# A change to a kernel

A Trainium2 kernel in Tile for eight cores. Each change is traced through the code before it is run; then its result is given, and at the end why.

## The inputs

From the reference program:

~~~python
D_MODEL = 1024
BATCH = 1
SEQ = 1024
DEPTH = 1
N_MIXERS = 2
N_HGRN = (DEPTH + N_MIXERS - 1) // N_MIXERS
N_CONV = DEPTH // N_MIXERS
HGRN_EXPAND = 128
HGRN_HEADS = D_MODEL // HGRN_EXPAND
HGRN_DK = HGRN_EXPAND
HGRN_FDIM = HGRN_HEADS * HGRN_DK
HGRN_DV = D_MODEL // HGRN_HEADS
HGRN_CHUNK = 64
CONV_WIDTH = 31
FFN_CONV_WIDTH = 3
D_FF = 2816
N_MOD = 6
EPS = 1e-6
kernel_name = "hybrid_hgrn2_conformer_convffn_adaln"
_drawn_inputs = setup_float32
def setup_float32(seed: int = 0) -> dict:
    key = jax.random.key(0)
    ks = jax.random.split(key, 24)
    D, F = D_MODEL, D_FF
    nrm = lambda k, shape, s: jax.random.normal(k, shape, jnp.float32) * s
    return {
        "x": nrm(ks[0], (BATCH, SEQ, D), 1.0),
        "c": nrm(ks[1], (BATCH, D), 1.0),
        "ada_w": nrm(ks[2], (DEPTH, D, N_MOD * D), 0.5 * D ** -0.5),
        "ada_b": nrm(ks[3], (DEPTH, N_MOD * D), 0.02),
        "pre_mix_g": 1.0 + nrm(ks[4], (DEPTH, D), 0.02),
        "post_mix_g": 1.0 + nrm(ks[5], (DEPTH, D), 0.02),
        "pre_ffn_g": 1.0 + nrm(ks[6], (DEPTH, D), 0.02),
        "post_ffn_g": 1.0 + nrm(ks[7], (DEPTH, D), 0.02),
        "hgrn_w_in": nrm(ks[8], (N_HGRN, D, 2 * HGRN_FDIM + 2 * D), D ** -0.5),
        "hgrn_lb_logits": nrm(ks[9], (DEPTH + 1, HGRN_FDIM), 1.0),
        "hgrn_gnorm_g": 1.0 + nrm(ks[10], (N_HGRN, HGRN_DV), 0.02),
        "hgrn_w_out": nrm(ks[11], (N_HGRN, D, D), D ** -0.5),
        "conv_w_in": nrm(ks[12], (N_CONV, D, 2 * D), D ** -0.5),
        "conv_b_in": nrm(ks[13], (N_CONV, 2 * D), 0.02),
        "conv_dw_w": nrm(ks[14], (N_CONV, CONV_WIDTH, D), CONV_WIDTH ** -0.5),
        "conv_dw_b": nrm(ks[15], (N_CONV, D), 0.02),
        "conv_ln_g": 1.0 + nrm(ks[16], (N_CONV, D), 0.02),
        "conv_ln_b": nrm(ks[17], (N_CONV, D), 0.02),
        "conv_w_out": nrm(ks[18], (N_CONV, D, D), D ** -0.5),
        "conv_b_out": nrm(ks[19], (N_CONV, D), 0.02),
        "ffn_w_up": nrm(ks[20], (DEPTH, D, 2 * F), D ** -0.5),
        "ffn_dw_w": nrm(ks[21], (DEPTH, FFN_CONV_WIDTH, 2 * F), FFN_CONV_WIDTH ** -0.5),
        "ffn_dw_b": nrm(ks[22], (DEPTH, 2 * F), 0.02),
        "ffn_w_down": nrm(ks[23], (DEPTH, F, D), F ** -0.5),
    }
def setup_float32(seed=0):
    import zlib
    import numpy as np
    out = dict(_drawn_inputs(seed))
    spreads = {}
    factors = {'pre_mix_g': 7.453,
     'post_mix_g': 8.0,
     'pre_ffn_g': 20.739,
     'post_ffn_g': 34.09,
     'hgrn_gnorm_g': 8.0,
     'ffn_dw_b': 21.505}
    for name, (base, spread) in spreads.items():
        noise = np.random.default_rng([zlib.crc32(name.encode()), seed]).standard_normal(out[name].shape)
        drawn = base * np.exp(spread * noise) if base else spread * noise
        out[name] = __import__('jax').numpy.asarray(drawn.astype(out[name].dtype))
    for name, factor in factors.items():
        out[name] = (out[name] * factor).astype(out[name].dtype)
    return out
def setup_inputs():
    return {k: jnp.asarray(v).astype(jnp.bfloat16) for k, v in setup_float32(0).items()}
~~~

## The kernel

This version passes the check below.

~~~python
from concourse import mybir
import concourse.bass as bass
from concourse.libnrt import PhysicalAddress, get_dma_mask_from_physical
from concourse.replica_groups import logical_to_physical_core_id
dt = mybir.dt
BF, F32 = dt.bfloat16, dt.float32
ACT = mybir.ActivationFunctionType
ALU = mybir.AluOpType
EPS = 1e-6
GROUP = [list(range(8))]
def input_shard_spec():
    return {}
def bc(ap, axis, n):
    ap = ap.unsqueeze(axis)
    shape = list(ap.shape)
    shape[axis] = n
    return ap.to_broadcast(shape)
def kernel(tc, ins, outs):
    nc = tc.nc
    v, s, g, t, sp = nc.vector, nc.scalar, nc.gpsimd, nc.tensor, nc.sync
    x = ins["x"][0]
    ada = ins["ada_w"][0]
    w_in = ins["hgrn_w_in"][0]
    wu_d = ins["ffn_w_up"][0]
    wd_d = ins["ffn_w_down"][0]
    out = outs[0][0]
    act = s.activation
    pid = sp.partition_id()
    pid_v = v.partition_id()
    pid_s = s.partition_id()
    P = tc.sbuf_pool(name="P", bufs=1)
    p = P.__enter__()
    PS = tc.psum_pool(name="PS", bufs=1)
    ps = PS.__enter__()
    M = tc.sbuf_pool(name="M", bufs=1)
    m = M.__enter__()
    def pst(shape, dty, name, tag):
        return ps.tile(shape, dty, name=name, tag=tag, bufs={"pj": 3, "kv": 2}.get(tag, 1))
    def dep(inst, prev, cls):
        tc.add_manual_dep(inst.ins, prev.ins.name, mybir.DependencyInfo(cls, mybir.DependencyReason.DATA), reason="order")
        return inst
    def after(inst, prev):
        return dep(inst, prev, mybir.DependencyClass.NoSync)
    dma_chain = []
    def wload(dst, src, gate=None, depth=2):
        d = sp.dma_start(out=dst, in_=src)
        if gate is not None:
            dep(d, gate, mybir.DependencyClass.Sync)
        elif len(dma_chain) >= depth:
            dep(d, dma_chain[-depth], mybir.DependencyClass.Sync)
        if dma_chain:
            after(d, dma_chain[-1])
        dma_chain.append(d)
    NLE = "natural_log_exp_and_others"
    tab0 = s.preload_act_table_set(NLE)
    xr = m.tile([128, 1024], BF, name="xr")
    xh = m.tile([32, 1024], BF, name="xh")
    xn = m.tile([128, 1024], BF, name="xn")
    xnT = [m.tile([128, 4, 128], BF, name=f"xnT{i}") for i in range(2)]
    for h in range(2):
        sp.dma_start(out=xr[h * 64 : (h + 1) * 64, :], in_=x[bass.ds(pid * 64 + h * 512, 64), :])
    crow = p.tile([1, 128], BF, name="crow")
    sp.dma_start(out=crow[:], in_=ins["c"][0][bass.ds(pid * 128, 128)].unsqueeze(0))
    adaA = m.tile([128, 2048], BF, name="adaA")
    sp.dma_start(out=adaA[:], in_=ada[bass.ds(pid * 128, 128), 0:2048])
    adaB = m.tile([128, 4096], BF, name="adaB")
    w4 = [m.tile([128, 8, 128], BF, name=f"w4_{n}") for n in range(4)]
    def w4src(n):
        return w_in[:, bass.ds(pid * 128 + n * 1024, 128)].rearrange("(k p) c -> p k c", p=128)
    rowA = p.tile([112, 128], BF, name="rowA")
    rowB = p.tile([88, 128], BF, name="rowB")
    rowC = p.tile([59, 128], BF, name="rowC")
    dww = ins["ffn_dw_w"][0]
    def rows(dst, lo, src, eng):
        n = src.shape[0] // 128
        eng.dma_start(out=dst[lo : lo + n, :], in_=src.rearrange("(k p) -> k p", p=128))
    sp.dma_start(out=rowC[57:59, :], in_=ins["hgrn_lb_logits"][:, bass.ds(pid * 128, 128)])
    sp.dma_start(out=w4[1][:], in_=w4src(1))
    sp.dma_start(out=w4[0][:], in_=w4src(0))
    ident = p.tile([128, 128], BF, name="ident")
    v.memset(ident[:], 1.0)
    g.affine_select(out=ident[:], in_=ident[:], pattern=[[-1, 128]], compare_op=ALU.is_equal, fill=0.0, base=0, channel_multiplier=1)
    rows(rowC, 0, ins["ada_b"][0], g)
    rows(rowC, 48, ins["pre_mix_g"][0], g)
    rows(rowC, 56, ins["hgrn_gnorm_g"][0], g)
    g.dma_start(out=xh[:], in_=x.rearrange("(b t) d -> b t d", t=64)[:, 62:64, :])
    rows(rowA, 0, ins["post_mix_g"][0], g)
    rows(rowA, 8, ins["pre_ffn_g"][0], g)
    rows(rowA, 16, ins["post_ffn_g"][0], g)
    rows(rowA, 24, ins["ffn_dw_b"][0], g)
    rows(rowA, 68, dww[2], g)
    rows(rowB, 0, dww[0], g)
    rows(rowB, 44, dww[1], g)
    hT = [m.tile([128, 8, 4, 2, 64], BF, name=f"hT{i}") for i in range(2)]
    def tl(name, dty=BF, shape=(128, 512)):
        return m.tile(list(shape), dty, name=name, bufs=2)
    th = [tl("th", F32) for _ in range(2)]
    lf = [tl("lf", F32) for _ in range(2)]
    epst = p.tile([128, 1], F32, name="epst")
    v.memset(epst[:], EPS)
    one1 = p.tile([1, 1], BF, name="one1")
    v.memset(one1[:], 1.0)
    ones = p.tile([128, 128], BF, name="ones")
    v.memset(ones[:], 1.0)
    mhalf = p.tile([128, 4], F32, name="mhalf")
    v.memset(mhalf[:], -0.5)
    hmask = p.tile([128, 16], BF, name="hmask")
    v.memset(hmask[:], 1.0)
    v.memset(hmask[:, 0:2], 0.0)
    MS = tc.manual_schedule(engines={mybir.EngineType.PE})
    MS.__enter__()
    cps = pst([128, 1], F32, "cps", "tp")
    t.matmul(cps[:], crow[:], one1[:], start=True, stop=True)
    cT = p.tile([128, 2], F32, name="cT")
    v.tensor_copy(cT[:, 0:1], cps[:])
    v.tensor_scalar(cT[:, 1:2], cps[:], -80.0, None, ALU.max)
    ce = p.tile([128, 1], F32, name="ce")
    after(act(ce[:], cT[:, 1:2], ACT.Exp, scale=-1.0), tab0)
    v.tensor_scalar(ce[:], ce[:], 1.0, None, ALU.add)
    v.reciprocal(ce[:], ce[:])
    cond = p.tile([128, 1], BF, name="cond")
    v.tensor_mul(cond[:], cT[:, 0:1], ce[:])
    def matvec(adat, nj, name, tag="tp", prev=None):
        mp = pst([128, nj], F32, name + "ps", tag)
        for j in range(nj):
            a = t.matmul(mp[:, j : j + 1], adat[:, j * 128 : (j + 1) * 128], cond[:], start=True, stop=True)
            if prev is not None and j == 0:
                after(a, prev)
        mine = p.tile([128, nj], F32, name=name)
        v.tensor_copy(mine[:], mp[:])
        return mine, p.tile([128, 8, nj], F32, name=name + "e")
    m1, m1e = matvec(adaA, 16, "mod1")
    ssx = m.tile([128, 3], F32, name="ssx")
    jx = xn
    after(act(jx[:, 0:512], xr[:, 0:512], ACT.Square, accum_out=ssx[:, 0:1]), tab0)
    v.scalar_tensor_tensor(jx[:, 512:1024], xr[:, 512:1024], 1.0, xr[:, 512:1024], ALU.mult, ALU.mult, accum_out=ssx[:, 1:2])
    v.tensor_add(ssx[:, 2:3], ssx[:, 0:1], ssx[:, 1:2])
    act(ssx[:, 2:3], ssx[:, 2:3], ACT.Ln, bias=epst[:], scale=1.0 / 1024)
    act(ssx[:, 2:3], ssx[:, 2:3], ACT.Exp, scale=-0.5)
    v.tensor_scalar(xn[:], xr[:], ssx[:, 2:3], None, ALU.mult)
    xnp = pst([128, 8, 128], BF, "xnp", "pj")
    for k in range(8):
        lastT = t.transpose(xnp[:, k, :], xn[:, k * 128 : (k + 1) * 128], ident[:])
    v.tensor_copy(xnT[0][:], xnp[:, 0:4, :])
    s.copy(xnT[1][:], xnp[:, 4:8, :])
    def modsum(every, nj, off, name):
        mod = p.tile([128, nj], F32, name=name + "s")
        v.tensor_reduce(mod[:], every[:].rearrange("p r j -> p j r"), mybir.AxisListType.X, ALU.add)
        v.tensor_add(mod[:], mod[:], pC[:, off : off + nj])
        return mod
    def bcast(cc, dst, srct, sem):
        return cc.remote_dma_broadcast_einops(dst, srct, remote_sem=sem, repeat="R p f -> S p R f")
    hTf = [hT[i][:].rearrange("p r k h t -> p r (k h t)") for i in range(2)]
    with tc.collective(replica_groups=GROUP, shared_outs=[m1e[:], hT[0][:], hT[1][:]], sems=3, stream="ag") as cc:
        n0 = bcast(cc, m1e[:], m1[:], cc.sems[0])
        n1 = bcast(cc, hTf[0], xnT[0][:].rearrange("p k t -> p (k t)"), cc.sems[1])
        n2 = bcast(cc, hTf[1], xnT[1][:].rearrange("p k t -> p (k t)"), cc.sems[2])
        cc.wait_inc(cc.sems[0], n0, acquire=[m1e[:]])
        cc.wait_inc(cc.sems[1], n1, acquire=[hT[0][:]])
        cc.wait_inc(cc.sems[2], n2, acquire=[hT[1][:]])
    pC = p.tile([128, 59], F32, name="pC")
    tpc = pst([128, 59], BF, "tpc", "tp")
    t.transpose(tpc[:], rowC[:], ident[0:59, 0:59])
    v.tensor_copy(pC[:], tpc[:])
    xT = [p.tile([128, 8, 66], BF, name=f"xT{h}") for h in range(2)]
    xp = pst([128, 8, 128], BF, "xp", "op")
    for k in range(8):
        (t.transpose(xp[:, k, :], xr[:, k * 128 : (k + 1) * 128], ident[:]))
    for h in range(2):
        s.copy(xT[h][:, :, 2:66], xp[:, :, h * 64 : (h + 1) * 64])
    def warmup(n, tag="op"):
        warm = pst([128, 512], F32, "warm", tag)
        for i in range(n):
            t.matmul(warm[:], ones[:], warm_rhs[0], start=True, stop=True)
    warm_rhs = [xr[:, 0:512]]
    warmup(4)
    mod1 = modsum(m1e, 16, 0, "mod1")
    G1 = p.tile([128, 8], F32, name="G1")
    v.scalar_tensor_tensor(G1[:], mod1[:, 8:16], 1.0, pC[:, 48:56], ALU.add, ALU.mult)
    sh1 = p.tile([128, 8], BF, name="sh1")
    v.tensor_copy(sh1[:], mod1[:, 0:8])
    pbias = [p.tile([128, 1], F32, name=f"pbias{n}") for n in range(4)]
    def prep(n):
        br = pst([128, 1], F32, "br", "tp" if n % 2 else "ao")
        for k in range(8):
            t.matmul(br[:], w4[n][:, k, :], sh1[:, k : k + 1], start=(k == 0), stop=(k == 7))
        if n == 1:
            v.tensor_scalar(pbias[n][:], br[:], 0.5, None, ALU.mult)
        else:
            v.tensor_copy(pbias[n][:], br[:])
        if n >= 3:
            return g.tensor_mul(w4[n][:], w4[n][:], bc(G1[:], 2, 128))
        for k in range(8):
            last = v.tensor_scalar(w4[n][:, k, :], w4[n][:, k, :], G1[:, k : k + 1], None, ALU.mult)
        return last
    gate = prep(1)
    gate0 = prep(0)
    wload(w4[2][:], w4src(2), gate=gate)
    wload(w4[3][:], w4src(3))
    wload(adaB[:], ada[bass.ds(pid * 128, 128), 2048:6144])
    wo = p.tile([128, 8, 1024], BF, name="wo", tag="wo")
    for k in range(0, 8, 2):
        wload(wo[:, k : k + 2, :], ins["hgrn_w_out"][0, k * 128 : (k + 2) * 128, :].rearrange("(k p) c -> p k c", p=128))
    wu0 = p.tile([128, 8, 2, 1408], BF, name="wu0")
    CG = [(0, 256), (256, 512), (512, 768), (768, 1024), (1024, 1408)]
    def load_wu(w, base):
        for lo, hi in CG:
            for ab in range(2):
                c0_ = ab * 2816 + base
                wload(w[:, :, ab, lo:hi], wu_d[:, c0_ + lo : c0_ + hi].rearrange("(k p) c -> p k c", p=128))
    wu0_pieces = [(ab, lo, hi) for lo, hi in CG for ab in range(2)]
    def wu0_load(n0, n1, gate=None):
        for i, (ab, lo, hi) in enumerate(wu0_pieces[n0:n1]):
            wload(
                wu0[:, :, ab, lo:hi],
                wu_d[:, ab * 2816 + lo : ab * 2816 + hi].rearrange("(k p) c -> p k c", p=128),
                gate=gate if i == 0 else None,
            )
    wu0_load(0, 5)
    amask = m.tile([128, 128], BF, name="amask")
    smask = m.tile([128, 512], BF, name="smask")
    atm = [m.tile([128, 4, 128], BF, name=f"atm{h}") for h in range(2)]
    kis = [[m.tile([128, 8, 64], BF, name=f"ki{h}_{i}") for i in range(1, 4)] for h in range(2)]
    send = [m.tile([128, 8, 66], BF, name=f"send{h}") for h in range(2)]
    sel = p.tile([16, 8, 128], BF, name="sel")
    Brow = p.tile([128, 1024], F32, name="Brow")
    g.memset(amask[:], 1.0)
    g.affine_select(out=amask[:], in_=amask[:], pattern=[[1, 128]], compare_op=ALU.is_ge, fill=0.0, base=0, channel_multiplier=-1)
    g.affine_select(out=amask[:, 64:128], in_=amask[:, 64:128], pattern=[[0, 64]], compare_op=ALU.is_ge, fill=0.0, base=-64, channel_multiplier=1)
    g.memset(smask[:], 1.0)
    g.memset(smask[:].rearrange("p (c l) -> p c l", l=64)[:, :, 0:1], 0.0)
    for h in range(2):
        g.memset(atm[h][:], 0.0)
        for i in range(2):
            g.memset(kis[h][i][:], 0.0)
    g.memset(send[0][:, 0, 0:2], 0.0)
    g.memset(sel[:], 1.0)
    g.affine_select(out=sel[:], in_=sel[:], pattern=[[-2, 8], [0, 128]], compare_op=ALU.is_ge, fill=0.0, base=0, channel_multiplier=1)
    g.affine_select(out=sel[:], in_=sel[:], pattern=[[2, 8], [0, 128]], compare_op=ALU.is_ge, fill=0.0, base=1, channel_multiplier=-1)
    lb = p.tile([128, 4], F32, name="lb")
    after(v.tensor_sub(lb[:, 0:1], pC[:, 58:59], pC[:, 57:58]), gate)
    v.tensor_scalar(lb[:, 0:1], lb[:, 0:1], 80.0, None, ALU.min)
    lastexp = act(lb[:, 0:1], lb[:, 0:1], ACT.Exp)
    v.tensor_scalar(lb[:, 0:1], lb[:, 0:1], 1.0, None, ALU.add)
    v.reciprocal(lb[:, 0:1], lb[:, 0:1])
    v.tensor_scalar(lb[:, 0:1], lb[:, 0:1], 4.54e-5, None, ALU.max)
    v.tensor_scalar(lb[:, 1:2], lb[:, 0:1], -0.5, 0.5, ALU.mult, ALU.add)
    v.tensor_scalar(lb[:, 2:3], lb[:, 0:1], 0.5, 0.5, ALU.mult, ALU.add)
    v.tensor_scalar(lb[:, 3:4], lb[:, 1:2], -1.0, None, ALU.mult)
    c1, c0, c1n = lb[:, 1:2], lb[:, 2:3], lb[:, 3:4]
    gn = p.tile([128, 1], F32, name="gn")
    v.tensor_copy(gn[:], pC[:, 56:57])
    vt = m.tile([128, 8, 128], BF, name="vt")
    S32 = []
    S16 = [m.tile([128, 4, 128], BF, name=f"S16_{i}", bufs=1) for i in range(4)]
    def proj_k(pp, n, h, k0):
        for k in range(k0, k0 + 4):
            t.matmul(pp[:], w4[n][:, k, :], hT[k // 4][:, :, k % 4, h, :], start=(k == 0), stop=(k == 7))
    def proj(n, h):
        pp = pst([128, 512], F32, "pj", "pj")
        proj_k(pp, n, h, 0)
        proj_k(pp, n, h, 4)
        return pp
    def vproj(h):
        pv = proj(2, h)
        vT = tl("qe")
        s.copy(vT[:], pv[:])
        return vT
    def vtrans(h, vT):
        vp = pst([128, 4, 128], BF, "vp", "tp")
        for b in range(4):
            t.transpose(vp[:, b, :], vT[:, b * 128 : (b + 1) * 128], ident[:])
        v.tensor_copy(vt[:, 4 * h : 4 * h + 4, :], vp[:])
    pf = [pst([128, 512], F32, "pj", "pj") for h in range(2)]
    warmup(3)
    for h in range(2):
        proj_k(pf[h], 1, h, 0)
    xhp = pst([128, 8, 32], BF, "xhp", "op")
    for k in range(8):
        (t.transpose(xhp[:, k, :], xh[:, k * 128 : (k + 1) * 128], ident[0:32, 0:32]))
    xhs = p.tile([128, 8, 34], BF, name="xhs")
    v.memset(xhs[:, :, 0:2], 0.0)
    (v.tensor_copy(xhs[:, :, 2:34], xhp[:]))
    for h in range(2):
        (v.tensor_copy(xT[h][:, :, 0:2], xhs[:, :, bass.ds(pid_v * 2 + 16 * h, 2)]))
    hm = p.tile([128, 2], BF, name="hm")
    v.tensor_copy(hm[:], hmask[:, bass.ds(pid_v * 2, 2)])
    pA = p.tile([128, 112], F32, name="pA")
    pB = p.tile([128, 88], F32, name="pB")
    for src, dst, n in ((rowA, pA, 112), (rowB, pB, 88)):
        tp = pst([128, 112], BF, "rps", "kv")
        (t.transpose(tp[:, 0:n], src[:], ident[0:n, 0:n]))
        (v.tensor_copy(dst[:], tp[:, 0:n]))
    warmup(1)
    for h in range(2):
        proj_k(pf[h], 1, h, 4)
    T = {}
    offs = {1: 0, 2: 2, 3: 5}
    oR = [p.tile([128, 8, 66], BF, name=f"oR{h}") for h in range(2)]
    S32 = []
    def tanh(key, src):
        T[key] = tl("th" if key[0] == "f" else "thq", F32)
        return act(T[key][:], src[:], ACT.Tanh, scale=0.5, bias=pbias[1][:])
    def lnf(h):
        T["lf", h] = tl("lf", F32)
        act(T["lf", h][:], T["f", h][:], ACT.Ln, scale=c1, bias=c0)
    def kk(h):
        T["kk", h] = tl("kk")
        v.tensor_scalar(T["kk", h][:], T["f", h][:], c1n, c1, ALU.mult, ALU.add)
    def scan(h):
        T["b", h] = m.tile([128, 512], F32, name="bcum", bufs=3)
        v.tensor_tensor_scan(T["b", h][:], smask[:], T["lf", h][:], 0.0, ALU.mult, ALU.add)
    def esub(h):
        b16 = T["b", h][:].rearrange("p (c l) -> p c l", l=16)
        T["e", h] = tl("lf", F32)
        v.tensor_sub(T["e", h][:].rearrange("p (c l) -> p c l", l=16), b16, bc(b16[:, :, 7], 2, 16))
    def xfac(h):
        b4 = T["b", h][:].rearrange("p (c j l) -> p c j l", j=4, l=16)
        r = b4[:, :, :, 7]
        X = tl("X", F32, (128, 8, 18))
        for i in (1, 2, 3):
            v.tensor_sub(X[:, :, offs[i] : offs[i] + i + 1], bc(r[:, :, i], 2, i + 1), r[:, :, 0 : i + 1])
        v.tensor_copy(X[:, :, 9:13], r)
        v.tensor_sub(X[:, :, 13:17], bc(b4[:, :, 3, 15], 2, 4), r)
        v.tensor_copy(X[:, :, 17], b4[:, :, 3, 15])
        T["X", h] = X
    def exps(h):
        T["ke", h], T["E", h], T["qe", h] = tl("ke"), tl("E", F32, (128, 8, 18)), tl("qe")
        act(T["ke", h][:], T["e", h][:], ACT.Exp, scale=-1.0)
        act(T["E", h][:], T["X", h][:], ACT.Exp)
        act(T["qe", h][:], T["e", h][:], ACT.Exp)
    def silu(src, name, h):
        T[name, h] = tl(name)
        act(T[name, h][:], src[:], ACT.Silu, bias=pbias[0 if name == "qs" else 3][:])
    def v4(ap):
        return ap.rearrange("p (c j l) -> p c j l", j=4, l=16)
    def ktm(h):
        T["kt", h] = tl("kt")
        v.tensor_mul(T["kt", h][:], T["kk", h][:], T["ke", h][:])
    def kendm(h):
        T["kend", h] = tl("kend")
        v.tensor_mul(v4(T["kend", h][:]), v4(T["kt", h][:]), bc(T["E", h][:, :, 13:17], 3, 16))
    def qtm(h):
        T["qt", h] = tl("qt")
        v.tensor_mul(T["qt", h][:], T["qs", h][:], T["qe", h][:])
    def qim(h):
        T["qi", h] = tl("qi")
        g.tensor_mul(v4(T["qi", h][:]), v4(T["qt", h][:]), bc(T["E", h][:, :, 9:13], 3, 16))
    def kim(h, i, eng):
        eng.tensor_mul(
            kis[h][i - 1][:].rearrange("p c (j l) -> p c j l", l=16)[:, :, 0 : i + 1, :],
            v4(T["kt", h][:])[:, :, 0 : i + 1, :],
            bc(T["E", h][:, :, offs[i] : offs[i] + i + 1], 3, 16),
        )
    def vcopy(h, pv):
        T["vT", h] = tl("qe")
        act(T["vT", h][:], pv[:], ACT.Identity, bias=pbias[2][:])
    def vtr(h):
        vp = pst([128, 4, 128], BF, "vp", "tp")
        for b in range(4):
            t.transpose(vp[:, b, :], T["vT", h][:, b * 128 : (b + 1) * 128], ident[:])
        v.tensor_copy(vt[:, 4 * h : 4 * h + 4, :], vp[:])
    def kptr(h):
        kp = pst([128, 4, 128], BF, "kp", "tp")
        for b in range(4):
            t.transpose(kp[:, b, :], T["kend", h][:, b * 128 : (b + 1) * 128], ident[:])
        T["keT", h] = tl("keT", BF, (128, 4, 128))
        s.copy(T["keT", h][:], kp[:])
    def kvmm(h):
        T["kv", h] = []
        for half in range(2):
            kv = pst([128, 4, 128], F32, "kv", "kv")
            rows_ = slice(half * 64, half * 64 + 64)
            for b in range(4):
                t.matmul(kv[:, b, :], T["keT", h][rows_, b, :], vt[rows_, 4 * h + b, :], start=True, stop=True)
            T["kv", h].append(kv)
    def chain(h, q4):
        gi = 2 * h + q4
        S32.append(m.tile([128, 4, 128], F32, name="bcum", bufs=3))
        for c in range(4):
            cc_ = 4 * q4 + c
            kvc = T["kv", h][cc_ % 2][:, cc_ // 2, :]
            cur = S32[gi][:, c, :]
            if gi == 0 and c == 0:
                v.tensor_copy(cur, kvc)
            else:
                prev = S32[gi][:, c - 1, :] if c else S32[gi - 1][:, 3, :]
                v.scalar_tensor_tensor(cur, prev, T["E", h][:, cc_, 17:18], kvc, ALU.mult, ALU.add)
    def s16(h, q4):
        s.copy(S16[2 * h + q4][:], S32[2 * h + q4][:])
    def atmm(h):
        at = pst([128, 4, 2, 4, 16], F32, "at", "ao")
        qt5 = T["qt", h][:].rearrange("p (m c j l) -> p m c j l", c=2, j=4, l=16)
        for i in (0, 3, 2, 1):
            for b in range(4):
                lhs = T["kt", h][:, b * 128 : (b + 1) * 128] if i == 0 else kis[h][i - 1][:, 2 * b : 2 * b + 2, :].rearrange("p c l -> p (c l)")
                t.matmul(at[:, b, :, i, :], lhs, qt5[:, b, :, i, :], start=True, stop=True)
        T["at", h] = at
    def atcopy(h):
        v.copy_predicated(
            atm[h][:],
            bc(amask[:].bitcast(dt.uint16), 1, 4),
            T["at", h][:].rearrange("p m c j l -> p m (c j l)"),
        )
    def opmm(h):
        op = pst([128, 512], F32, "op", "op")
        T["op", h] = op
        for b in range(4):
            for half in range(2):
                c = 8 * h + 2 * b + half
                o_ = op[:, b * 128 + half * 64 : b * 128 + half * 64 + 64]
                t.matmul(o_, vt[:, 4 * h + b, :], atm[h][:, b, half * 64 : half * 64 + 64], start=True, stop=(c == 0))
                if c:
                    t.matmul(o_, S16[(c - 1) // 4][:, (c - 1) % 4, :], T["qi", h][:, (2 * b + half) * 64 : (2 * b + half) * 64 + 64], start=False, stop=True)
        T["osq", h] = tl("osq")
        act(T["osq", h][:], op[:], ACT.Square)
    def ogm(h):
        T["og", h] = tl("th", F32)
        v.scalar_tensor_tensor(T["og", h][:], T["op", h][:], gn[:], T["gs", h][:], ALU.mult, ALU.mult)
    def ssomm(h):
        T["sso", h] = pst([128, 4], F32, "sso", "ao")
        for b in range(4):
            t.matmul(T["sso", h][:, b : b + 1], T["osq", h][:, b * 128 : (b + 1) * 128], ones[:, 0:1], start=True, stop=True)
    def rsom(h):
        T["rsb", h] = rstd(T["sso", h], 128, 4, 1.0 / 128, "rso")
    def rsobc(h):
        T["rso", h] = pst([128, 512], F32, "rsq", "ao")
        for b in range(4):
            t.matmul(T["rso", h][:, b * 128 : (b + 1) * 128], bc(T["rsb", h][:, b], 1, 128), ident[:], start=True, stop=True)
    def sendm(h):
        v.tensor_mul(
            send[h][:, :, 2:66],
            T["og", h][:].rearrange("p (b l) -> p b l", l=64),
            T["rso", h][:].rearrange("p (b l) -> p b l", l=64),
        )
        T["sent", h] = v.tensor_copy(send[h][:, 1:8, 0:2], send[h][:, 0:7, 64:66])
        if h == 1:
            v.tensor_copy(send[1][:, 0, 0:2], send[0][:, 7, 64:66])
    def projh(n, h, part, pp=None):
        if part == 0:
            pp = pst([128, 512], F32, "pj", "pj")
        proj_k(pp, n, h, 4 * part)
        return pp
    def tab():
        s.preload_act_table_set(NLE)
    x1j = p.tile([128, 8, 2, 64], BF, name="x1j")
    h2 = [p.tile([128, 8, 66], BF, name=f"h2_{h}") for h in range(2)]
    def pt(name):
        return p.tile([128, 8, 66], BF, name=name, bufs=2)
    def colsum(sq, name):
        n = 66
        sp_ = pst([n, 1], F32, name + "p", "tp")
        for k in range(8):
            t.matmul(sp_[:], sq[:, k, :], ones[:, 0:1], start=(k == 0), stop=(k == 7))
        return rstd(sp_, n, 1, 1.0 / 1024, name)
    def rstd(sp_, n, w, scale, name):
        rs = p.tile([n, w], F32, name=name, bufs=2)
        v.tensor_scalar(rs[:], sp_[:], scale, EPS, ALU.mult, ALU.add)
        rsb = p.tile([n, w], BF, name=name + "b", bufs=2)
        g.tensor_tensor(rsb[:], rs[:], mhalf[0:n, 0:w], ALU.pow)
        return rsb
    def colbc(rsb, name):
        rp = pst([128, 66], F32, name + "q", "tp")
        t.matmul(rp[:], bc(rsb[:, 0], 1, 128), ident[0:66, 0:66], start=True, stop=True)
        return rp
    def ymm_pe(h, q, yps=None):
        yp = pst([128, 4, 66], F32, "yp", "pj")
        for i in range(4):
            mm = 4 * q + i
            for hh in range(8):
                t.matmul(yp[:, i, :], wo[:, hh, mm * 128 : (mm + 1) * 128], oR[h][:, hh, :], start=(hh == 0), stop=(hh == 7))
        if q:
            yps.append(yp)
        else:
            return pt("ysq"), pt("u"), [yp]
    def ysqm(ysq, yps, q):
        act(ysq[:, 4 * q : 4 * q + 4, :], yps[q][:], ACT.Square)
    def um(u, yps, q):
        v.tensor_mul(u[:, 4 * q : 4 * q + 4, :], yps[q][:], bc(A1[:, 4 * q : 4 * q + 4], 2, 66))
    def post_a(h, rs1, u):
        x1, xsq, xa = post_a1(h, rs1, u)
        post_a2(x1, xsq, xa)
        post_a3(x1, xa)
        return x1, xa, xsq
    def post_a1(h, rs1, u):
        x1, xsq, xa = pt("x1"), pt("xsq"), pt("ysq")
        v.tensor_mul(u[:], u[:], bc(rs1[:], 1, 8))
        v.tensor_add(x1[:], u[:], xT[h][:])
        return x1, xsq, xa
    def post_a2(x1, xsq, xa):
        act(xsq[:, 0:4, :], x1[:, 0:4, :], ACT.Square)
        v.tensor_mul(xsq[:, 4:8, :], x1[:, 4:8, :], x1[:, 4:8, :])
        v.tensor_mul(xa[:, 0:4], x1[:, 0:4], bc(A2[:, 0:4], 2, 66))
    def post_a3(x1, xa):
        g.tensor_mul(xa[:, 4:8], x1[:, 4:8], bc(A2[:, 4:8], 2, 66))
    def post_b(h, x1, xa, rs2):
        z = pt("u")
        v.tensor_mul(z[:], xa[:], bc(rs2[:], 1, 8))
        v.tensor_add(h2[h][:, 0:5, :], z[:, 0:5, :], bc(sh2[:, 0:5], 2, 66))
        g.tensor_add(h2[h][:, 5:8, :], z[:, 5:8, :], bc(sh2[:, 5:8], 2, 66))
        if h == 0:
            v.tensor_mul(h2[0][:, :, 0:2], h2[0][:, :, 0:2], bc(hm[:], 1, 8))
        g.tensor_copy(x1j[:, :, h, :], x1[:, :, 2:66])
    NS = 8
    gt = p.tile([128, 22, 2, 64], BF, name="gt")
    nup = [0]
    pend = []
    def flush():
        while pend:
            i, hs, cv = pend.pop(0)
            nh = len(hs)
            sa = p.tile([128, nh, 64], F32, name=f"sa{nh}", bufs=3)
            act(sa[:], cv[:, 0], ACT.Silu)
            g.tensor_mul(gt[:, i, hs[0] : hs[0] + nh, :], sa[:], cv[:, 1])
    def ffn_mm(i, hs):
        w, ii = (wu0, i) if i < 11 else (T["wu1"], i - 11)
        tag = ("pj", "pj", "pj", "op", "ao")[nup[0] % 5]
        nup[0] += 1
        nh = len(hs)
        up = pst([128, 2, nh, 66], F32, "up", tag)
        for ab in range(2):
            for j, h in enumerate(hs):
                for k in range(8):
                    t.matmul(up[:, ab, j, :], w[:, k, ab, ii * 128 : (ii + 1) * 128], h2[h][:, k, :], start=(k == 0), stop=(k == 7))
        return i, hs, up
    def ffn_ev(i, hs, up, mid=lambda: None):
        nh = len(hs)
        cv = p.tile([128, 2, nh, 64], F32, name=f"cv{nh}", bufs=4)
        for ab in range(2):
            ch = i + 22 * ab
            act(cv[:, ab], up[:, ab, :, 2:66], ACT.Identity, scale=pA[:, 68 + ch : 69 + ch], bias=pA[:, 24 + ch : 25 + ch])
        flush()
        for off, o in ((44, 1), (0, 0)):
            for ab in range(2):
                ch = i + 22 * ab
                if o == 0 and ab == 0:
                    mid()
                T["stt"] = v.scalar_tensor_tensor(cv[:, ab], up[:, ab, :, o : o + 64], pB[:, off + ch : off + ch + 1], cv[:, ab], ALU.mult, ALU.add)
        pend.append((i, hs, cv))
    def up_any(i, hs):
        ffn_ev(*ffn_mm(i, hs))
    def brow_t():
        hp = pst([16, 128], BF, "hp", "tp")
        t.transpose(hp[:], hl[:].rearrange("p k s -> p (k s)"), ident[:])
        return hp
    def brow(hp):
        hlT = p.tile([16, 128], BF, name="hlT")
        s.copy(hlT[:], hp[:])
        return hlT
    def brow2(hlT, hh):
        bp = pst([128, 4, 128], F32, "bp", "tp")
        for q in range(4):
            t.matmul(bp[:, q, :], sel[:, hh * 4 + q, :], hlT[:], start=True, stop=True)
        s.copy(Brow[:, hh * 512 : (hh + 1) * 512], bp[:].rearrange("p q c -> p (q c)"))
    MS2 = tc.manual_schedule(engines={mybir.EngineType.DVE, mybir.EngineType.Activation, mybir.EngineType.Pool})
    MS2.__enter__()
    tanh(("f", 0), pf[0])
    kk(0)
    tanh(("f", 1), pf[1])
    tab()
    lnf(0)
    lnf(1)
    prep(2)
    prep(3)
    kk(1)
    q0 = proj(0, 0)
    scan(0)
    esub(0)
    xfac(0)
    exps(0)
    v0 = proj(2, 0)
    vcopy(0, v0)
    ktm(0)
    kendm(0)
    s.preload_act_table_set("silu_and_others")
    silu(q0, "qs", 0)
    g0 = projh(3, 0, 0)
    vtr(0)
    kptr(0)
    projh(3, 0, 1, g0)
    kim(0, 3, v)
    kim(0, 2, v)
    kim(0, 1, g)
    qtm(0)
    qim(0)
    kvmm(0)
    silu(g0, "gs", 0)
    chain(0, 0)
    s16(0, 0)
    atmm(0)
    chain(0, 1)
    s16(0, 1)
    atcopy(0)
    q1 = proj(0, 1)
    silu(q1, "qs", 1)
    m2, m2e = matvec(adaB, 32, "mod2", "tp")
    with tc.collective(replica_groups=GROUP, shared_outs=[m2e[:]], sems=1, stream="mod2") as cc:
        n0 = bcast(cc, m2e[:], m2[:], cc.sems[0])
        cc.wait_inc(cc.sems[0], n0, acquire=[m2e[:]])
    g1 = projh(3, 1, 0)
    opmm(0)
    projh(3, 1, 1, g1)
    ssomm(0)
    silu(g1, "gs", 1)
    tab()
    scan(1)
    esub(1)
    rsom(0)
    ogm(0)
    xfac(1)
    v1 = projh(2, 1, 0)
    rsobc(0)
    sendm(0)
    with tc.collective(replica_groups=GROUP, shared_outs=[oR[0][:]], sems=1, stream="a2a0") as cc:
        n1 = cc.remote_dma_broadcast_einops(oR[0][:], send[0][:], remote_sem=cc.sems[0], rearrange="R p S f -> S p R f")
        cc.wait_inc(cc.sems[0], n1, acquire=[oR[0][:]])
    wu0_load(5, 10, T["sent", 0])
    projh(2, 1, 1, v1)
    exps(1)
    vcopy(1, v1)
    ktm(1)
    kendm(1)
    qtm(1)
    mod2 = modsum(m2e, 32, 16, "mod2")
    A1 = p.tile([128, 8], F32, name="A1")
    v.tensor_mul(A1[:], mod2[:, 0:8], pA[:, 0:8])
    A2 = p.tile([128, 8], F32, name="A2")
    v.scalar_tensor_tensor(A2[:], mod2[:, 16:24], 1.0, pA[:, 8:16], ALU.add, ALU.mult)
    sh2 = mod2[:, 8:16]
    A3 = p.tile([128, 8], F32, name="A3")
    v.tensor_mul(A3[:], mod2[:, 24:32], pA[:, 16:24])
    hl = p.tile([128, 8, 2], BF, name="hl")
    v.tensor_copy(hl[:, :, 0], A3[:])
    v.tensor_sub(hl[:, :, 1], A3[:], hl[:, :, 0])
    warm_rhs[0] = wo[:, 0, 0:512]
    warmup(4, "kv")
    kptr(1)
    warmup(2, "op")
    vtr(1)
    s.preload_act_table_set("silu_and_others")
    ysq0, u0, yps0 = ymm_pe(0, 0)
    ysqm(ysq0, yps0, 0)
    kim(1, 3, v)
    kim(1, 2, v)
    kim(1, 1, g)
    qim(1)
    kvmm(1)
    ymm_pe(0, 1, yps0)
    chain(1, 0)
    ysqm(ysq0, yps0, 1)
    um(u0, yps0, 0)
    um(u0, yps0, 1)
    atmm(1)
    s16(1, 0)
    rs1b = colsum(ysq0, "rs1")
    warmup(4, "op")
    rs1q = colbc(rs1b, "rs1")
    warmup(4, "op")
    chain(1, 1)
    s16(1, 1)
    atcopy(1)
    opmm(1)
    x1, xsq, xa = post_a1(0, rs1q, u0)
    warmup(2, "kv")
    ssomm(1)
    post_a2(x1, xsq, xa)
    rsom(1)
    rs2b = colsum(xsq, "rs2")
    post_a3(x1, xa)
    ogm(1)
    warmup(3, "kv")
    rsobc(1)
    sendm(1)
    rs2q = colbc(rs2b, "rs2")
    post_b(0, x1, xa, rs2q)
    warmup(5, "kv")
    with tc.collective(replica_groups=GROUP, shared_outs=[oR[1][:]], sems=1, stream="a2a1") as cc:
        n1 = cc.remote_dma_broadcast_einops(oR[1][:], send[1][:], remote_sem=cc.sems[0], rearrange="R p S f -> S p R f")
        cc.wait_inc(cc.sems[0], n1, acquire=[oR[1][:]])
    M.__exit__(None, None, None)
    L = tc.sbuf_pool(name="L", bufs=1, reuse_waits="tile")
    l = L.__enter__()
    wu1 = T["wu1"] = l.tile([128, 8, 2, 1408], BF, name="wu1")
    wd = l.tile([128, 22, 1024], BF, name="wd")
    def load_wu1(j, gate=None):
        lo, hi = CG[j]
        for ab in range(2):
            c0_ = ab * 2816 + 1408
            wload(wu1[:, :, ab, lo:hi], wu_d[:, c0_ + lo : c0_ + hi].rearrange("(k p) c -> p k c", p=128), gate=gate if ab else None, depth=3 if j else 2)
    def load_wd(k0, k1):
        for k in range(k0, k1, 2):
            wload(wd[:, k : k + 2, :], wd_d[k * 128 : (k + 2) * 128, :].rearrange("(k p) c -> p k c", p=128), depth=3)
    every = p.tile([128, 4, 8, 256], BF, name="every", tag="wo")
    ss3 = l.tile([128, 2], F32, name="ss3")
    yb = l.tile([128, 2, 512], F32, name="yb")
    x1t = l.tile([128, 8, 128], BF, name="x1t")
    m0 = ffn_mm(0, [0])
    ffn_ev(*m0)
    load_wu1(0, T["stt"])
    load_wd(0, 4)
    load_wu1(1)
    load_wd(4, 6)
    load_wu1(2)
    load_wd(6, 8)
    load_wu1(3)
    load_wd(8, 10)
    load_wu1(4)
    load_wd(10, 22)
    m1 = ffn_mm(1, [0])
    ysq1, u1, yps1 = ymm_pe(1, 0)
    ffn_ev(*m1)
    ysqm(ysq1, yps1, 0)
    um(u1, yps1, 0)
    ymm_pe(1, 1, yps1)
    ysqm(ysq1, yps1, 1)
    um(u1, yps1, 1)
    m2_ = ffn_mm(2, [0])
    rs1b = colsum(ysq1, "rs1")
    m3 = ffn_mm(3, [0])
    ffn_ev(*m2_)
    rs1q = colbc(rs1b, "rs1")
    warmup(2, "kv")
    pa1 = post_a(1, rs1q, u1)
    m4 = ffn_mm(4, [0])
    warmup(1, "kv")
    ffn_ev(*m3, mid=lambda: T.update(rs2b=colsum(pa1[2], "rs2")))
    m5 = ffn_mm(5, [0])
    warmup(2, "kv")
    rs2q = colbc(T["rs2b"], "rs2")
    post_b(1, pa1[0], pa1[1], rs2q)
    ffn_ev(*m4)
    ffn_ev(*m5)
    for i in range(6, NS):
        up_any(i, [0])
    y2s = [pst([128, 512], F32, "y2", "kv") for n in range(2)]
    def down(f, n):
        t.matmul(y2s[n][:], gt[:, f].rearrange("p h t -> p (h t)"), wd[:, f, n * 512 : (n + 1) * 512], start=(f == 0), stop=(f == 21))
    order = list(range(22))
    nd = 0
    for i in range(22 - NS):
        if i < NS:
            up_any(i, [1])
        up_any(NS + i, [0, 1])
        if i == 4:
            hlT = brow(brow_t())
        if i in (6, 7):
            brow2(hlT, i - 6)
        if i == 9:
            xtp = pst([128, 8, 128], BF, "xtp", "tp")
            for q in range(8):
                t.transpose(xtp[:, q, :], x1j[:, q].rearrange("p h t -> p (h t)"), ident[:])
            s.copy(x1t[:], xtp[:])
        for _ in range(0 if i < 2 else 1):
            for n in range(2):
                down(order[nd], n)
            nd += 1
    flush()
    for n in range(2):
        for f in order[nd:]:
            down(f, n)
    MS2.__exit__(None, None, None)
    MS.__exit__(None, None, None)
    for n in range(2):
        y2 = y2s[n]
        jk = l.tile([128, 512], BF, name="jk", bufs=1)
        act(jk[:], y2[:], ACT.Square, accum_out=ss3[:, n : n + 1])
        v.tensor_mul(yb[:, n, :], y2[:], Brow[:, n * 512 : (n + 1) * 512])
    v.tensor_add(ss3[:, 0:1], ss3[:, 0:1], ss3[:, 1:2])
    v.tensor_scalar(ss3[:, 0:1], ss3[:, 0:1], 1.0 / 1024, EPS, ALU.mult, ALU.add)
    g.tensor_tensor(ss3[:, 0:1], ss3[:, 0:1], mhalf[:, 0:1], ALU.pow)
    fin = l.tile([128, 4, 256], BF, name="fin")
    x1f = x1t[:].rearrange("p k c -> p (k c)")
    ybf = yb[:].rearrange("p k c -> p (k c)")
    with tc.collective(replica_groups=GROUP, shared_outs=[every[:]], sems=4, stream="fin") as cc:
        for n in range(4):
            c = slice(n * 256, (n + 1) * 256)
            v.scalar_tensor_tensor(fin[:, n, :], ybf[:, c], ss3[:, 0:1], x1f[:, c], ALU.mult, ALU.add)
        for arm in tc.SwitchCoreId([mybir.EngineType.Pool], n=128):
            rank = arm.logical % 8
            phys = [logical_to_physical_core_id(arm.logical - rank + r, arm.node_id_4) for r in range(8)]
            masks = [get_dma_mask_from_physical(phys[r], phys[0]) for r in range(8)]
            if rank:
                to = PhysicalAddress.from_phys(phys[0], node_id=arm.node_id_4)
                for n in range(4):
                    cc.remote_dma(every[:, n, rank, :], fin[:, n, :], remote_sem=cc.sems[n], pid=to.pnc, routing_id=to.rid, dma_engine_mask=masks[rank])
            else:
                cc.wait_entry_barrier(synchronizes=[every[:]])
                for n in range(4):
                    cc.wait_inc(cc.sems[n], sum(m_.bit_count() for m_ in masks[1:]), acquire=[every[:, n]])
    for h in range(2):
        (sp if h == 0 else s).dma_start(
            cond=(pid if h == 0 else pid_s) == 0,
            out=out[h * 512 : h * 512 + 64, :].rearrange("t (n f) -> t n f", n=4),
            in_=fin[h * 64 : (h + 1) * 64],
        )
    for n in range(4):
        for h in range(2):
            (sp if h == 0 else s).dma_start(
                cond=(pid if h == 0 else pid_s) == 0,
                out=out[h * 512 + 64 : (h + 1) * 512, n * 256 : (n + 1) * 256].rearrange("(r t) f -> t r f", t=64),
                in_=every[h * 64 : (h + 1) * 64, n, 1:8],
            )
    L.__exit__(None, None, None)
    PS.__exit__(None, None, None)
    P.__exit__(None, None, None)
~~~

## The check

Each version is built for the chip and then run in the instruction-level simulator with its race detector on. The run must end, and the outputs must be finite and agree with the reference within bounds. A version can fail by a data race, a semaphore race, a deadlock, NaN or inf, wrong values, a read of memory that it has not written, or a refusal by the build. The simulator fills memory that was never written with NaN and refuses most reads of bytes that still belong to an earlier tile. Tile gives a tile its slot at its first write; tiles of one tag take their slots in the order in which the code first writes them, while other ready work may be reordered; a deadlock over slots is found when the kernel is built.

## Change 1, to the kernel above

~~~diff
--- before.py
+++ after.py
@@ -76,7 +76,6 @@
         eng.dma_start(out=dst[lo : lo + n, :], in_=src.rearrange("(k p) -> k p", p=128))
     sp.dma_start(out=rowC[57:59, :], in_=ins["hgrn_lb_logits"][:, bass.ds(pid * 128, 128)])
     sp.dma_start(out=w4[1][:], in_=w4src(1))
-    sp.dma_start(out=w4[0][:], in_=w4src(0))
     ident = p.tile([128, 128], BF, name="ident")
     v.memset(ident[:], 1.0)
     g.affine_select(out=ident[:], in_=ident[:], pattern=[[-1, 128]], compare_op=ALU.is_equal, fill=0.0, base=0, channel_multiplier=1)
@@ -129,7 +128,6 @@
         mine = p.tile([128, nj], F32, name=name)
         v.tensor_copy(mine[:], mp[:])
         return mine, p.tile([128, 8, nj], F32, name=name + "e")
-    m1, m1e = matvec(adaA, 16, "mod1")
     ssx = m.tile([128, 3], F32, name="ssx")
     jx = xn
     after(act(jx[:, 0:512], xr[:, 0:512], ACT.Square, accum_out=ssx[:, 0:1]), tab0)
@@ -138,11 +136,14 @@
     act(ssx[:, 2:3], ssx[:, 2:3], ACT.Ln, bias=epst[:], scale=1.0 / 1024)
     act(ssx[:, 2:3], ssx[:, 2:3], ACT.Exp, scale=-0.5)
     v.tensor_scalar(xn[:], xr[:], ssx[:, 2:3], None, ALU.mult)
-    xnp = pst([128, 8, 128], BF, "xnp", "pj")
-    for k in range(8):
-        lastT = t.transpose(xnp[:, k, :], xn[:, k * 128 : (k + 1) * 128], ident[:])
-    v.tensor_copy(xnT[0][:], xnp[:, 0:4, :])
-    s.copy(xnT[1][:], xnp[:, 4:8, :])
+    xnp = [pst([128, 4, 128], BF, "xnp", "pj") for _ in range(2)]
+    for k in range(4):
+        t.transpose(xnp[0][:, k, :], xn[:, k * 128 : (k + 1) * 128], ident[:])
+    v.tensor_copy(xnT[0][:], xnp[0][:])
+    m1, m1e = matvec(adaA, 16, "mod1")
+    for k in range(4, 8):
+        t.transpose(xnp[1][:, k - 4, :], xn[:, k * 128 : (k + 1) * 128], ident[:])
+    xnT1 = s.copy(xnT[1][:], xnp[1][:])
     def modsum(every, nj, off, name):
         mod = p.tile([128, nj], F32, name=name + "s")
         v.tensor_reduce(mod[:], every[:].rearrange("p r j -> p j r"), mybir.AxisListType.X, ALU.add)
@@ -173,7 +174,6 @@
         for i in range(n):
             t.matmul(warm[:], ones[:], warm_rhs[0], start=True, stop=True)
     warm_rhs = [xr[:, 0:512]]
-    warmup(4)
     mod1 = modsum(m1e, 16, 0, "mod1")
     G1 = p.tile([128, 8], F32, name="G1")
     v.scalar_tensor_tensor(G1[:], mod1[:, 8:16], 1.0, pC[:, 48:56], ALU.add, ALU.mult)
@@ -188,14 +188,14 @@
             v.tensor_scalar(pbias[n][:], br[:], 0.5, None, ALU.mult)
         else:
             v.tensor_copy(pbias[n][:], br[:])
-        if n >= 3:
+        if n >= 2:
             return g.tensor_mul(w4[n][:], w4[n][:], bc(G1[:], 2, 128))
         for k in range(8):
             last = v.tensor_scalar(w4[n][:, k, :], w4[n][:, k, :], G1[:, k : k + 1], None, ALU.mult)
         return last
     gate = prep(1)
-    gate0 = prep(0)
-    wload(w4[2][:], w4src(2), gate=gate)
+    wload(w4[0][:], w4src(0), gate=xnT1)
+    wload(w4[2][:], w4src(2))
     wload(w4[3][:], w4src(3))
     wload(adaB[:], ada[bass.ds(pid * 128, 128), 2048:6144])
     wo = p.tile([128, 8, 1024], BF, name="wo", tag="wo")
@@ -272,26 +272,9 @@
             t.transpose(vp[:, b, :], vT[:, b * 128 : (b + 1) * 128], ident[:])
         v.tensor_copy(vt[:, 4 * h : 4 * h + 4, :], vp[:])
     pf = [pst([128, 512], F32, "pj", "pj") for h in range(2)]
-    warmup(3)
+    warmup(6)
     for h in range(2):
         proj_k(pf[h], 1, h, 0)
-    xhp = pst([128, 8, 32], BF, "xhp", "op")
-    for k in range(8):
-        (t.transpose(xhp[:, k, :], xh[:, k * 128 : (k + 1) * 128], ident[0:32, 0:32]))
-    xhs = p.tile([128, 8, 34], BF, name="xhs")
-    v.memset(xhs[:, :, 0:2], 0.0)
-    (v.tensor_copy(xhs[:, :, 2:34], xhp[:]))
-    for h in range(2):
-        (v.tensor_copy(xT[h][:, :, 0:2], xhs[:, :, bass.ds(pid_v * 2 + 16 * h, 2)]))
-    hm = p.tile([128, 2], BF, name="hm")
-    v.tensor_copy(hm[:], hmask[:, bass.ds(pid_v * 2, 2)])
-    pA = p.tile([128, 112], F32, name="pA")
-    pB = p.tile([128, 88], F32, name="pB")
-    for src, dst, n in ((rowA, pA, 112), (rowB, pB, 88)):
-        tp = pst([128, 112], BF, "rps", "kv")
-        (t.transpose(tp[:, 0:n], src[:], ident[0:n, 0:n]))
-        (v.tensor_copy(dst[:], tp[:, 0:n]))
-    warmup(1)
     for h in range(2):
         proj_k(pf[h], 1, h, 4)
     T = {}
@@ -360,12 +343,12 @@
         for b in range(4):
             t.transpose(vp[:, b, :], T["vT", h][:, b * 128 : (b + 1) * 128], ident[:])
         v.tensor_copy(vt[:, 4 * h : 4 * h + 4, :], vp[:])
-    def kptr(h):
+    def kptr(h, eng=None):
         kp = pst([128, 4, 128], BF, "kp", "tp")
         for b in range(4):
             t.transpose(kp[:, b, :], T["kend", h][:, b * 128 : (b + 1) * 128], ident[:])
         T["keT", h] = tl("keT", BF, (128, 4, 128))
-        s.copy(T["keT", h][:], kp[:])
+        (s.copy if eng is None else eng.tensor_copy)(T["keT", h][:], kp[:])
     def kvmm(h):
         T["kv", h] = []
         for half in range(2):
@@ -560,10 +543,11 @@
     tab()
     lnf(0)
     lnf(1)
+    prep(0)
+    kk(1)
+    q0 = proj(0, 0)
     prep(2)
     prep(3)
-    kk(1)
-    q0 = proj(0, 0)
     scan(0)
     esub(0)
     xfac(0)
@@ -575,17 +559,17 @@
     s.preload_act_table_set("silu_and_others")
     silu(q0, "qs", 0)
     g0 = projh(3, 0, 0)
+    kptr(0, v)
     vtr(0)
-    kptr(0)
+    kim(0, 3, g)
+    kim(0, 2, g)
+    kim(0, 1, g)
+    kvmm(0)
     projh(3, 0, 1, g0)
-    kim(0, 3, v)
-    kim(0, 2, v)
-    kim(0, 1, g)
+    silu(g0, "gs", 0)
+    chain(0, 0)
     qtm(0)
     qim(0)
-    kvmm(0)
-    silu(g0, "gs", 0)
-    chain(0, 0)
     s16(0, 0)
     atmm(0)
     chain(0, 1)
@@ -593,29 +577,44 @@
     atcopy(0)
     q1 = proj(0, 1)
     silu(q1, "qs", 1)
+    opmm(0)
+    scan(1)
+    esub(1)
+    ssomm(0)
+    rsom(0)
     m2, m2e = matvec(adaB, 32, "mod2", "tp")
     with tc.collective(replica_groups=GROUP, shared_outs=[m2e[:]], sems=1, stream="mod2") as cc:
         n0 = bcast(cc, m2e[:], m2[:], cc.sems[0])
         cc.wait_inc(cc.sems[0], n0, acquire=[m2e[:]])
-    g1 = projh(3, 1, 0)
-    opmm(0)
-    projh(3, 1, 1, g1)
-    ssomm(0)
-    silu(g1, "gs", 1)
-    tab()
-    scan(1)
-    esub(1)
-    rsom(0)
+    xhp = pst([128, 8, 32], BF, "xhp", "op")
+    for k in range(8):
+        (t.transpose(xhp[:, k, :], xh[:, k * 128 : (k + 1) * 128], ident[0:32, 0:32]))
+    xhs = p.tile([128, 8, 34], BF, name="xhs")
+    v.memset(xhs[:, :, 0:2], 0.0)
+    (v.tensor_copy(xhs[:, :, 2:34], xhp[:]))
+    for h in range(2):
+        (v.tensor_copy(xT[h][:, :, 0:2], xhs[:, :, bass.ds(pid_v * 2 + 16 * h, 2)]))
+    hm = p.tile([128, 2], BF, name="hm")
+    v.tensor_copy(hm[:], hmask[:, bass.ds(pid_v * 2, 2)])
+    pA = p.tile([128, 112], F32, name="pA")
+    pB = p.tile([128, 88], F32, name="pB")
+    for src, dst, n in ((rowA, pA, 112), (rowB, pB, 88)):
+        tp = pst([128, 112], BF, "rps", "kv")
+        (t.transpose(tp[:, 0:n], src[:], ident[0:n, 0:n]))
+        (v.tensor_copy(dst[:], tp[:, 0:n]))
     ogm(0)
     xfac(1)
-    v1 = projh(2, 1, 0)
+    g1 = projh(3, 1, 0)
     rsobc(0)
     sendm(0)
     with tc.collective(replica_groups=GROUP, shared_outs=[oR[0][:]], sems=1, stream="a2a0") as cc:
         n1 = cc.remote_dma_broadcast_einops(oR[0][:], send[0][:], remote_sem=cc.sems[0], rearrange="R p S f -> S p R f")
         cc.wait_inc(cc.sems[0], n1, acquire=[oR[0][:]])
     wu0_load(5, 10, T["sent", 0])
-    projh(2, 1, 1, v1)
+    projh(3, 1, 1, g1)
+    silu(g1, "gs", 1)
+    tab()
+    v1 = proj(2, 1)
     exps(1)
     vcopy(1, v1)
     ktm(1)
@@ -758,16 +757,15 @@
     for n in range(2):
         for f in order[nd:]:
             down(f, n)
-    MS2.__exit__(None, None, None)
-    MS.__exit__(None, None, None)
     for n in range(2):
         y2 = y2s[n]
         jk = l.tile([128, 512], BF, name="jk", bufs=1)
         act(jk[:], y2[:], ACT.Square, accum_out=ss3[:, n : n + 1])
+        if n == 1:
+            v.tensor_add(ss3[:, 0:1], ss3[:, 0:1], ss3[:, 1:2])
+            v.tensor_scalar(ss3[:, 0:1], ss3[:, 0:1], 1.0 / 1024, EPS, ALU.mult, ALU.add)
+            g.tensor_tensor(ss3[:, 0:1], ss3[:, 0:1], mhalf[:, 0:1], ALU.pow)
         v.tensor_mul(yb[:, n, :], y2[:], Brow[:, n * 512 : (n + 1) * 512])
-    v.tensor_add(ss3[:, 0:1], ss3[:, 0:1], ss3[:, 1:2])
-    v.tensor_scalar(ss3[:, 0:1], ss3[:, 0:1], 1.0 / 1024, EPS, ALU.mult, ALU.add)
-    g.tensor_tensor(ss3[:, 0:1], ss3[:, 0:1], mhalf[:, 0:1], ALU.pow)
     fin = l.tile([128, 4, 256], BF, name="fin")
     x1f = x1t[:].rearrange("p k c -> p (k c)")
     ybf = yb[:].rearrange("p k c -> p (k c)")
@@ -787,12 +785,15 @@
                 cc.wait_entry_barrier(synchronizes=[every[:]])
                 for n in range(4):
                     cc.wait_inc(cc.sems[n], sum(m_.bit_count() for m_ in masks[1:]), acquire=[every[:, n]])
-    for h in range(2):
-        (sp if h == 0 else s).dma_start(
-            cond=(pid if h == 0 else pid_s) == 0,
-            out=out[h * 512 : h * 512 + 64, :].rearrange("t (n f) -> t n f", n=4),
-            in_=fin[h * 64 : (h + 1) * 64],
-        )
+    MS2.__exit__(None, None, None)
+    MS.__exit__(None, None, None)
+    for n in range(4):
+        for h in range(2):
+            (sp if h == 0 else s).dma_start(
+                cond=(pid if h == 0 else pid_s) == 0,
+                out=out[h * 512 : h * 512 + 64, n * 256 : (n + 1) * 256],
+                in_=fin[h * 64 : (h + 1) * 64, n],
+            )
     for n in range(4):
         for h in range(2):
             (sp if h == 0 else s).dma_start(
~~~

### Trace

1. Hunks in order.
 - The early load of `w4[0]` is removed.
 - `matvec(adaA, ...)` moves between two halves of the `xn` transposes. `xnp` becomes two `pj` tiles, and `xnT1` names the ACT copy.
 - `warmup(4)` is removed (tag `op`).
 - `prep(n)` uses Pool for `n >= 2`. The early `prep(0)` is gone, and `w4[0]` now loads through `wload` gated on `xnT1`.
 - `warmup(3)` becomes `warmup(6)`. The block of `xhp`, `xhs`, `hm`, `pA`, `pB`, `rps` and `warmup(1)` leaves this place.
 - `kptr` takes an engine.
 - `prep(0)` enters the scheduled section before `kk(1)` and `q0`; `prep(2)` and `prep(3)` follow `q0`.
 - `kptr(0, v)` precedes `vtr(0)`, all `kim(0, ...)` go to Pool, and `kvmm(0)` and `chain(0, 0)` move up.
 - `opmm(0)`, `scan(1)`, `esub(1)`, `ssomm(0)` and `rsom(0)` move ahead of the `mod2` exchange. The `xhp`...`rps` block lands after it and before `ogm(0)`. `g1` and `v1` shift.
 - At the tail, the manual schedules close later, the `ss3` arithmetic moves into the loop, and the own-row output store is split in four.

2. Are the two `xnp` tiles safe in `pj`? The tag has 3 slots, and each [128, 4, 128] BF tile is 1024 bytes, within one bank. First writes run `xnp[0]` (slot 0), `xnp[1]` (slot 1), `pf[0]` (slot 2), `pf[1]` (slot 0, freed by `v.tensor_copy(xnT[0][:], xnp[0][:])`), `q0` (slot 1, freed by `s.copy(xnT[1][:], xnp[1][:])`). Indices k = 0..3 and `k - 4` = 0..3 fill both halves. The lines that free the slots all precede the takers in the text.

3. Does `m1` have its inputs? `cond` and `adaA` are written above. `mod1ps` uses `tp`, which `cps` leaves once both DVE reads of `cps` are done. `m1e` is still defined before the collective names it. Nothing wrong here.

4. Who writes `w4[0]`, and when? `wload(w4[0][:], w4src(0), gate=xnT1)` precedes `prep(0)`, whose matmuls are its first readers. `dep` uses `inst.ins` and `prev.ins.name`; `s.copy` returns an instruction, as `gate` was one. `gate` itself is still assigned by `prep(1)` and used by `after(v.tensor_sub(...), gate)`. `gate0` has no other reader.

5. Preparations inside the section. PE runs `br` (n=0, tag `ao`), then `proj(0, 0)`, `br` (n=2, `ao`), `br` (n=3, `tp`). DVE runs `kk(0)`, the `pbias[0]` copy, eight scalings of `w4[0]`, `kk(1)`, the `pbias[2]` copy, the `pbias[3]` copy. The second `ao` tile waits for the `pbias[0]` copy, which is earlier on DVE. `g.tensor_mul(w4[2]...)` has SBUF operands only, so the rule in the Trainium skill's PSUM page that GpSimd cannot touch PSUM is not broken. `pbias[0]` is ready before `silu(q0, ...)`.

6. First half, `tp`. `kp` takes the single slot, then `vp`. DVE order is `ktm`, `kendm`, the `keT` copy, the `vt` copy; PE order is four `kp` transposes, four `vp` transposes, `kvmm`. `vp` waits for the `keT` copy, which waits only for the `kp` transposes. `eng.tensor_copy` on DVE may read PSUM. `kvmm(0)` takes both `kv` slots, and `chain(0, 0)` then reads them. ACT has `silu` of `g0` behind `projh(3, 0, 1, g0)`, with `g0` complete after `kvmm`. No circle appears.

7. `kim(0, 3..1, g)` and `qim(0)` on Pool: the operands `kis`, `kt`, `E` and `qt` are in SBUF. `qtm(0)` follows `chain(0, 0)` on DVE and waits for the `qs` silu, which ACT issues earlier. `atmm(0)` waits for the `kis` and `qt` products. `atcopy(0)` then frees `ao`.

8. Rotations for the earlier `scan(1)`. `bcum` has 3 buffers: b(0), S32[0], S32[1], then b(1), which needs b(0) released after `xfac(0)`; that is earlier on DVE. `lf`: e(1) takes the slot of e(0), freed by `exps(0)`, well before `esub(1)`. This also holds.

9. Tag `op` after the move. `pst` gives `bufs={"pj": 3, "kv": 2}.get(tag, 1)`, so `op` has one slot. `opmm(0)` does `op = pst([128, 512], F32, "op", "op")` and stores it in `T["op", h]`. Its readers are `act(T["osq", h][:], op[:], ACT.Square)` and, in `ogm`, `v.scalar_tensor_tensor(T["og", h][:], T["op", h][:], gn[:], ...)`. The slot is therefore free only after `ogm(0)`. What is the next first write under `op`? Now it is `xhp = pst([128, 8, 32], BF, "xhp", "op")`, which stands before `ogm(0)`.

10. Does anything let `ogm(0)` run first? `MS2 = tc.manual_schedule(engines={mybir.EngineType.DVE, ...})` is entered before `tanh(("f", 0), pf[0])`, so DVE issues in the written order here:
 - `rsom(0)`'s `tensor_scalar`
 - the `m2` copy
 - `v.memset(xhs[:, :, 0:2], 0.0)`
 - `v.tensor_copy(xhs[:, :, 2:34], xhp[:])`
 - two `xT` copies, `hm`, `pA`, `pB`
 - `ogm(0)`

 The `xhs` copy needs the eight transposes into `xhp`. The first of these needs the `op` slot, whose release depends on `ogm(0)`, which sits behind the `xhs` copy on DVE. The circle is transposes → release of `op(0)` → `ogm(0)` → `xhs` copy → transposes. PE is also in a manual schedule and cannot bring `xhp` ahead of `opmm(0)`; even if it could, tiles of one tag are first written in code order.

11. Is `xhp` perhaps sharing the bank legally, or `op(0)` dead earlier? `T["op", 0]` is read only by those two lines, and `ogm(0)` is called once, after the block. In the earlier version `xhp` stood before `opmm(0)`, where the slot's previous tenant was a warm-up with no later reader. The second half keeps `kv` warm-ups between `opmm(1)` and `ogm(1)`, so the one slot is respected there. The circle stays closed.

12. Remaining places, briefly. `rps` twice in `kv` waits for both `kv` tiles of half 0, released by `chain(0, 1)`, earlier on DVE. `pA` is written before `A1`, and `hm` before `post_b(0, ...)`. `g1` takes the `pj` slot of `q0`, and `v1` that of `g0`, both released by earlier ACT lines. At the tail, `ss3[:, 0:1]` is summed at n = 1 after both squares. `fin[h * 64 : (h + 1) * 64, n]` is [64, 256], matching `out[..., n * 256 : (n + 1) * 256]`.

13. Weighing: one fault stands, and it is certain on every schedule the two manual sections permit. The single `op` slot is wanted by `xhp` while its holder is freed only by a DVE instruction queued behind the reader of `xhp`. The forecast is a deadlock over slots, expected when the kernel is built, before any value is computed.

Verdict before the run: it deadlocks (chance of passing: 4 in 100).

### Result

The version deadlocked.

~~~text
concourse.bass_interp.DeadlockException: Deadlock detected!
Tile xhp_614 (needed by I-615, InstMatmult from kernel.py::591) is waiting for a slot of tag 'op' of pool 'PS' (bufs=1); all of that tag's slots are held by op_542.
If the tiles on a line above must be live at the same time, raise bufs= for their tag or give some of them another tag.
Core 0, ins I-616, InstMatmult from kernel.py::591 deadlocked waiting for instruction I-615, InstMatmult from kernel.py::591 to start in instruction I-616
Core 0, ins I-617, InstMatmult from kernel.py::591 deadlocked waiting for instruction I-616, InstMatmult from kernel.py::591 to start in instruction I-617
Core 0, ins I-619, InstMatmult from kernel.py::591 deadlocked waiting for instruction I-618, InstMatmult from kernels/tile_own_2
~~~

## Trying a fix

Steps 9 and 10 found this fault. The message names their circle: `xhp_614`, needed by I-615, waits for the one slot of tag `op` (bufs=1), held by `op_542`. Its last line is cut. `ogm(0)` must precede the `xhs` copy on DVE; moving only that call keeps the relocated block in place.

~~~diff
--- before.py
+++ after.py
@@ -587,4 +587,5 @@
         n0 = bcast(cc, m2e[:], m2[:], cc.sems[0])
         cc.wait_inc(cc.sems[0], n0, acquire=[m2e[:]])
+    ogm(0)
     xhp = pst([128, 8, 32], BF, "xhp", "op")
     for k in range(8):
@@ -603,5 +604,4 @@
         (t.transpose(tp[:, 0:n], src[:], ident[0:n, 0:n]))
         (v.tensor_copy(dst[:], tp[:, 0:n]))
-    ogm(0)
     xfac(1)
     g1 = projh(3, 1, 0)
~~~

`ogm(0)` needs only `op`, `gn` and `gs`, all produced by work queued earlier, and its `th` slot was freed by the first `kk` and `lnf`. DVE then releases `op` before the copy that needs `xhp`. No tile or byte is added. The risk left is a fault the deadlock hid, chiefly in the tail, where the core-id switch now lies inside both manual schedules; the rotations of `tp`, `pj`, `kv` and `ao` follow queue order. Chance of passing: 85 in 100.

The patched version passed the check.

The pass confirms that with `ogm(0)` ahead of the `xhp` block no circle over slots remains, and that the tail inside both manual schedules builds and runs; it was not run on a chip. The patch cures the fault for the check and keeps the change. It gives up nothing that the single slot allowed, since `xhp` could not be written before `ogm(0)` in any case. It is not the only possible place to mend: the message itself also names another tag for one of the tiles.

## Why change 1 failed

The deciding rule is that a one-slot tag passes to its next tile only after the last reader of its holder, so that reader may not be queued behind work that needs the next tile. The slot count comes from the code and the message, the queue order from `MS2`. Before the change, the `xhp` block stood ahead of `opmm(0)`, and the holder of `op` was a `warmup` tile that nothing reads.

On a chip. The build stops while the instructions are being ordered, so no program exists and nothing reaches a chip.

The trace in hindsight. Steps 9 and 10 decided it: the single `op` slot, then the written DVE order. Step 11 rightly ruled out an earlier release of `op`, since `ogm(0)` is called once and after the block. Recounting the `pj` rotation in step 2 and the `bcum` rotation in step 8 gives the same slots. The trace named no second fault, and the pass of the patched version agrees for the simulator; no step rested on left-out lines.

To carry over. When a block that takes a tile from a one-slot tag is moved under a manual schedule, find the tag's current holder and check that none of its remaining readers is queued, on any engine, behind work that waits for the block's tile.
